# A change to a kernel

A Trainium2 kernel in raw Bass for eight cores. Each change is traced through the code before it is run; then its result is given, and at the end why.

## The inputs

From the reference program:

~~~python
D_MODEL = 1024
BATCH = 8
SEQ = 2048
DEPTH = 2
DEC_BATCH = 128
DEC_SEQ = 8
PAST_LEN = 16384
PAGE_SIZE = 128
MIX_WIDTH = D_MODEL
POOL_WIDTH = MIX_WIDTH // 2
CONV_WIDTH = MIX_WIDTH - POOL_WIDTH
POOL_WINDOWS = (2, 4, 8, 16)
N_POOL_GROUPS = len(POOL_WINDOWS)
POOL_GC = POOL_WIDTH // N_POOL_GROUPS
POOL_BUF = max(POOL_WINDOWS) - 1
CONV_K = 3
CONV_BUF = CONV_K - 1
N_CONV_HEADS = 8
D_FF = 4 * D_MODEL
PLE_DIM = 256
IN_COLS = POOL_WIDTH + 3 * CONV_WIDTH
EPS = 1e-6
kernel_name = "hybrid_pool_shortconv_decoder_step"
def setup_inputs(seed: int = 0) -> dict:
    key = jax.random.key(seed)
    ks = jax.random.split(key, 24)
    n = lambda k, s, sc=1.0: jax.random.normal(k, s, jnp.float32) * sc
    return {
        "x_prompt": n(ks[0], (BATCH, SEQ, D_MODEL)),
        "x_sample": n(ks[1], (DEC_BATCH, DEC_SEQ, D_MODEL)),
        "state_pool": n(ks[2], (DEPTH, DEC_BATCH, POOL_BUF, POOL_WIDTH)),
        "state_conv": n(ks[3], (DEPTH, DEC_BATCH, CONV_BUF, CONV_WIDTH)),
        "p_prompt": n(ks[4], (DEPTH, BATCH, SEQ, PLE_DIM)),
        "p_sample": n(ks[5], (DEPTH, DEC_BATCH, DEC_SEQ, PLE_DIM)),
        "norm_mix": 1.0 + n(ks[6], (DEPTH, D_MODEL), 0.05),
        "w_in": n(ks[7], (DEPTH, D_MODEL, IN_COLS), D_MODEL ** -0.5),
        "pool_w": n(ks[8], (DEPTH, N_POOL_GROUPS, POOL_GC, POOL_GC), POOL_GC ** -0.5),
        "pool_scale": 1.0 + n(ks[9], (DEPTH, POOL_WIDTH), 0.1),
        "conv_w": n(ks[10], (DEPTH, CONV_K, CONV_WIDTH), CONV_K ** -0.5),
        "conv_b": n(ks[11], (DEPTH, CONV_WIDTH), 0.02),
        "w_out": n(ks[12], (DEPTH, MIX_WIDTH, D_MODEL), MIX_WIDTH ** -0.5),
        "norm_mlp": 1.0 + n(ks[13], (DEPTH, D_MODEL), 0.05),
        "w_up": n(ks[14], (DEPTH, D_MODEL, D_FF), D_MODEL ** -0.5),
        "w_down": n(ks[15], (DEPTH, D_FF, D_MODEL), D_FF ** -0.5),
        "norm_ple": 1.0 + n(ks[16], (DEPTH, D_MODEL), 0.05),
        "w_ple_gate": n(ks[17], (DEPTH, D_MODEL, D_MODEL), D_MODEL ** -0.5),
        "w_ple_proj": n(ks[18], (DEPTH, PLE_DIM, D_MODEL), PLE_DIM ** -0.5),
        "norm_f": 1.0 + n(ks[19], (D_MODEL,), 0.05),
    }
~~~

## The kernel

This version passes the check below. Parts that the changes do not touch are left out, as marked.

~~~python
import numpy as np
from contextlib import ExitStack
import concourse.bass as bass
import concourse.mybir as mybir
from concourse.bass_utils import run_bass_kernel_spmd
F32 = mybir.dt.float32
BF16 = mybir.dt.bfloat16
AF = mybir.ActivationFunctionType
ALU = mybir.AluOpType
NCORES = 8
D = 1024
KT = 8
SEQ = 2048
NS = 128
NSEQ = 16
DSEQ = 8
DEPTH = 2
# ... lines 18 to 20 left out
POOL_BUF = 15
# ... lines 22 to 25 left out
TW = [512, 512, 512, 512, 128]
TOFF = [0, 512, 1024, 1536, 2048]
NTOK = SEQ + NS
NT = 5
SMP = 4
NSLOT = 9
# ... lines 32 to 38 left out
def by_tile():
    return [(c, t) for grp in ([0, SMP], [1], [2], [3]) for c in range(KT) for t in grp]
# ... lines 41 to 52 stand in the diff
    for c in range(4):
        woven += [(c, 1), (2 * c, SMP), (2 * c + 1, SMP)]
    return alone(0) + woven + alone(1)[4:] + alone(2) + alone(3)
def arrival():
    order = []
# ... lines 58 to 69 left out
    return shared(nm) and k in ((1, 3, 5) if nm[2] == 2 else (1, 4, 6))
def weight_blocks():
    out = []
    for l in range(DEPTH):
        for half in range(2):
# ... lines 75 to 81 stand in the diff
BLOCK_NO = {b: i for i, b in enumerate(BLOCKS)}
def block_of(key):
    kind, l = key[0], key[1]
    if kind == "in":
        part, g = key[2], key[3]
# ... lines 87 to 92 stand in the diff
def gathers(nm):
    return nm[2] != SMP and nm[:2] != ("mix", 0) and nm != ("fin", DEPTH - 1, 3)
# ... lines 95 to 97 left out
    return nm in (("mix", 1, SMP), ("fin", DEPTH - 1, SMP))
class Plan:
    def __init__(self):
        self.now, self.later, self.n = 0.0, [], 0
        self.bank, self.prior, self.held = {}, {}, set()
        self.next_bank, self.occupant = 0, [None] * 8
        self.steps = {}
        self.at = None
        self.slot, self.loads, self.slot_user, self.free = {}, {}, [None] * NSLOT, [True] * NSLOT
        self.before_load = {}
        self.issued, self.limit = 4, 4
        self.sums, self.rooted, self.waiting = {}, {}, {}
        self.lay_out()
    def take_bank(self, key, hold=False):
        while self.next_bank in self.held:
            self.next_bank = (self.next_bank + 1) % 8
        b = self.next_bank
        self.next_bank = (b + 1) % 8
        self.bank[key], self.prior[key], self.occupant[b] = b, self.occupant[b], key
        if hold:
            self.held.add(b)
        if key[0] in ("in", "out", "up", "down", "gate", "ple"):
            self.slot_user[self.slot[block_of(key)]] = key
        return b
    def more(self, limit=None):
        if limit is not None:
            self.limit = limit
        while self.issued < min(self.limit, len(BLOCKS)) and any(self.free):
            s = self.free.index(True)
# ... lines 127 to 133 stand in the diff
            self.free[self.slot[blk]] = True
            self.more()
    def put(self, *step):
        self.steps.setdefault(self.at, []).append(step)
# ... lines 138 to 156 left out
    def unit(self, key, t, n=KT):
        self.at = key
        self.advance(n * (TW[t] / 2400.0 + 0.0025))
    def follow(self, nm, k, wait, lag, pace, gap=1.5, then=None, head=None, slow=0.0):
        t = nm[2]
        gathered = gathers(nm)
        def square():
            self.put("sq", nm, k)
            if bunched(nm):
                if k == KT - 1:
                    self.after(lag, lambda: stat(None))
            elif reduced(nm):
                if k == KT - 1:
                    self.after(0.3, reduce)
            elif gathered:
                self.after(0.3, add)
            else:
                self.after(lag, lambda: stat(k))
        def add():
            self.put("add", nm, k)
            if k == KT - 1:
                self.after(8.7 + slow, lambda: stat(None))
# ... lines 179 to 215 left out
        self.after(wait, square)
    def lay_out(self):
        for i in range(4):
# ... lines 219 to 236 stand in the diff
    def first_half(self):
        def take(key, b):
            self.bank[key], self.prior[key], self.occupant[b] = b, self.occupant[b], key
# ... lines 240 to 257 left out
        self.at = ("first", "lead", 1)
# ... lines 259 to 263 left out
        self.at = ("first", "end", 1)
# ... lines 265 to 272 left out
        self.next_bank = 3
        self.at = ("in", 0, "b", 1, 3)
# ... lines 275 to 278 left out
        for half in in_halves(l):
# ... lines 280 to 291 left out
    def folds(self, l):
        def one(i):
            for gp in range(2):
                self.take_bank(("fold", l, i, gp))
# ... lines 296 to 318 stand in the diff
            joined = ("fin" if last else "mix", l if last else l + 1, 1) if t == SMP else None
            nm = ("fin", l, t) if last else ("mix", l + 1, t)
            self.take_bank(("gate", l, c, t))
            self.take_bank(("ple", l, c, t))
            if last:
                later = t == 3 and on_pool(c, t)
                pace = {SMP: 0.5, 1: 1.1, 2: 1.3, 3: 0.6}.get(t, 2.0)
                self.follow(nm, c, 4.4 if later else 3.0, 3.5 if t == 3 else 4.5, pace, gap=1.0 if t == 3 else 1.5, then="store", head=joined)
            else:
                pace = 0.9 if t == SMP else 2.4 if t == 3 else 2.0
                self.follow(nm, c, 3.0, 4.5, pace, gap=10.0 if t == 3 else 1.5, head=joined,
                            slow=3.0 if t == 3 else 0.0)
            self.unit(("gate", l, c, t), t, 10)
            if c % 2 and t == 3:
                self.done_with(("gate", l, c // 2))
                if c == KT - 1:
                    self.done_with(("ple", l, 0))
PLAN = Plan()
def norm_column(nm):
    return {"mix": V_NMIX + nm[1] * 8, "mlp": V_NMLP + nm[1] * 8, "ple": V_NPLE + nm[1] * 8, "fin": V_NF}[nm[0]]
class Signal:
    def __init__(self, nc, es, name, known, by=1):
        self.sem, self.name, self.by, self.n = es.enter_context(nc.semaphore(name)), name, by, 0
        self.known, self.seen = None if known is None else known[name], {}
    def up(self, key=None):
        self.n += self.by
        self.seen[key] = self.n
        return self.by
    def at(self, key):
        return 1 if self.known is None else self.known[key]
def program(known):
    nc = bass.Bass("TRN2", target_bir_lowering=False)
    dt_in = lambda name, shape: nc.dram_tensor(name, shape, F32, kind="ExternalInput").ap()
# ... lines 352 to 354 left out
    sp_in = dt_in("sp_in", [DEPTH, 128, 4, NSEQ * POOL_BUF])
    sc_in = dt_in("sc_in", [128, DEPTH, 4, NSEQ * CONV_BUF])
    p_in = dt_in("p_in", [DEPTH, 128, 2, NTOK])
# ... lines 358 to 371 left out
    plan = PLAN
    bank, steps, loads = plan.bank, plan.steps, plan.loads
    es = ExitStack()
    with es:
        sb = lambda name, shape, dt: es.enter_context(nc.sbuf_tensor(name, shape, dt))
        h = [sb(f"h{t}", [128, KT, TW[t]], F32) for t in range(NT)]
        xn = [sb(f"xn{t}", [128, KT, TW[t]], BF16) for t in range(NT)]
        fm_all = sb("fm", [128, KT * NTOK], BF16)
        fm = [fm_all[:, KT * TOFF[t]:KT * (TOFF[t] + TW[t])].rearrange("p (k n) -> p k n", k=KT) for t in range(NT)]
        ring = sb("ring", [128, NSLOT, KT * 256], BF16)
        pE = sb("pE", [128, 2176], F32)
        pT = pE[:].bitcast(BF16).rearrange("p (k n) -> p k n", k=2)
        sqf = sb("sqf", [128, 3, 512], F32)
        sqa = sb("sqa", [128, 2, 512], BF16)
        EH = sb("EH", [128, 4, NSEQ * POOL_BUF], F32)
# ... lines 387 to 397 left out
        arena = sb("arena", [128, 2600], F32)
        ps = [es.enter_context(nc.psum_tensor(f"ps{i}", [128, 512], F32)) for i in range(8)]
        af = lambda off, n: arena[:, off:off + n]
        E_T = [pE[:, i * 528:(i + 1) * 528] for i in range(4)]
# ... lines 402 to 408 stand in the diff
        stage = fm_all[:, KT * TOFF[3] + 6 * 512:KT * TOFF[3] + 8 * 512].bitcast(F32)
        first_sq = [sqf[:, i, :].bitcast(BF16)[:, j * 512:j * 512 + 512] for j in range(2) for i in range(3)]
        first_sq += [fm[t][:, k, :] for t in (2, 3) for k in (2, 3)]
        made = []
        def signal(name, by=1):
# ... lines 414 to 422 stand in the diff
        vec_in, cvh_in, eh_load, pw_in, p_load = [signal(n, 16) for n in ("vec_in", "cvh_in", "eh_load", "pw_in", "p_load")]
        st_npp, st_ncp, st_nps, st_ncs = [signal(n, 16) for n in ("st_npp", "st_ncp", "st_nps", "st_ncs")]
        st_y = [signal(f"st_y{i}", 16) for i in range(4)]
        vcol = lambda c: vec[:, c:c + 1]
        stored_before = {SMP: 0, 2: SMP, 3: 1}
        root_copy = {2: Z_T, 3: EH[:].rearrange("p a b -> p (a b)")[:, 0:512]}
# ... lines 429 to 434 stand in the diff
            name, l, t = nm
# ... lines 436 to 442 stand in the diff
            kind = key[0]
            if kind == "in":
                _, l, part, g, t = key
                if part == "u":
                    return cE, (l, g, t)
                if part == "c":
                    return cCV, (l, g, t)
# ... lines 450 to 457 stand in the diff
                _, l, c, t = key
                return (prod, (l, c, t)) if on_pool(c, t) else (hres, ("gate", l, c, t))
            if kind == "fold":
# ... lines 461 to 464 left out
        def square_place(nm, k):
            odd = gathered.index(nm) % 2
            if k == 0:
                return 2 if odd else 0
            return ((1, 0) if odd else (1, 2))[(k - 1) % 2]
# ... lines 470 to 474 left out
        u_turns, c_turns = [], []
# ... lines 476 to 488 left out
        u_before = lambda x: u_turns[u_at[x] - 4] if u_at[x] >= 4 else None
        c_before = lambda x: c_turns[c_at[x] - 2] if c_at[x] >= 2 else None
        c_last = lambda x: c_turns[c_at[x] - 1] if c_at[x] >= 1 else None
# ... lines 492 to 499 stand in the diff
        p_turns = {u: i for i, u in enumerate(p_keys)}
        last_in = lambda l: (l, 3, 3)
        def tensor_program(e):
            def bank_free(key):
                prior = plan.prior[key]
                if prior is not None and prior[0] != "warm":
                    s, at = read_by(prior)
                    e.wait_ge(s.sem, s.at(at))
            def weights_in(key, cc):
                blk = block_of(key)
                s = slot_in[plan.slot[blk]]
                e.wait_ge(s.sem, s.at(blk))
                if cc and BLOCK_NO[blk] < 4:
                    e.wait_ge(late_in[BLOCK_NO[blk]].sem, late_in[BLOCK_NO[blk]].at(blk))
            def product(key, cc, act, t, ready=None, n=KT):
                b, tw, blk = bank[key], TW[t], block_of(key)
                bank_free(key)
                for k in range(n):
                    if ready:
                        ready(k)
                    mm = e.matmul(ps[b][:, 0:tw], lhsT=wcol(blk, cc, k), rhs=act[t][:, k, :], start=k == 0, stop=k == n - 1)
                mm.then_inc(full.sem, full.up(key))
# ... lines 522 to 590 left out
            def lead(t, order):
                for i, k in order:
                    key = ("in", 0, PARTS[i], 0, t)
                    if k == 0:
                        bank_free(key)
                        if t == 0:
                            weights_in(key, 0)
                    if i == 0:
                        e.wait_ge(xnd.sem, xnd.at((("mix", 0, t), k)))
# ... lines 600 to 605 stand in the diff
                first_sums(("mix", 0, 0), k, k + 2)
                warm(1 + k // 2, (8, 8, 8, 30)[k // 2])
# ... lines 608 to 628 left out
            for l in range(DEPTH):
# ... lines 630 to 638 left out
                for c, t in by_tile():
                    key = ("out", l, c, t)
                    if t == 0:
                        e.wait_ge(fold.sem, fold.at(("fold", l, c // 2, 1)))
                    def mixed(k, t=t, c=c):
                        if c == 0:
                            if k < 4:
                                e.wait_ge(win.sem, win.at((l, k, t)))
                            else:
                                e.wait_ge(tap.sem, tap.at(("y", l, k - 4, t)))
                    product(key, c % 2, fm, t, mixed)
                    behind(key)
                for q in range(4):
                    for c, t in up_order(q):
                        key = ("up", l, q, c, t)
                        if t == 0 and c % 2 == 0:
# ... lines 655 to 668 stand in the diff
                    if t in (0, SMP) and c % 2 == 0:
                        weights_in(key, 0)
                    product(key, c % 2, xn, t, normed(("ple", l, t)) if c == 0 else None)
                    bank_free(key2)
                    if (c, t) == (0, 0):
                        weights_in(key2, 0)
                        e.wait_ge(p_load.sem, p_load.at(l))
                    for kk in range(2):
                        mm = e.matmul(ps[bank[key2]][:, 0:TW[t]], lhsT=ring[:, plan.slot[("ple", l, 0)], kk * D + c * 128:kk * D + c * 128 + 128],
# ... lines 678 to 681 left out
        def scalar_program(e):
            def take_root(nms):
                for nm in nms:
                    b, tw = bank[("stat", nm)], TW[nm[2]]
                    e.wait_ge(full.sem, full.at(("stat", nm, KT - 1 if nm[:2] == ("mix", 0) else None)))
                    e.activation(out=ps[b][:, 0:tw], in_=ps[b][:, 0:tw], func=AF.Ln, scale=1.0 / D, bias=EPS).then_inc(root.sem, root.up(("ln", nm)))
                for nm in nms:
                    b, tw = bank[("stat", nm)], TW[nm[2]]
                    e.wait_ge(root.sem, root.at(("ln", nm)))
                    if shared(nm):
                        if nm[2] == 3:
                            e.wait_ge(st_nps.sem, st_nps.at(DEPTH - 1))
                        e.activation(out=root_copy[nm[2]], in_=ps[b][:, 0:tw], func=AF.Exp, scale=-0.5).then_inc(root.sem, root.up(("copy", nm)))
                        e.wait_ge(root.sem, root.at(("copy", nm)))
                    e.activation(out=ps[b][:, 0:tw], in_=ps[b][:, 0:tw], func=AF.Exp, scale=-0.5).then_inc(root.sem, root.up(nm))
            def behind(key):
# ... lines 698 to 704 stand in the diff
                            e.activation(out=sqs[:, k, :], in_=h[t][:, k, :], func=AF.Square).then_inc(sq.sem, sq.up((nm, k)))
                            continue
                        if not gathers(nm):
                            if k == 0:
                                e.wait_ge(full.sem, full.at(("gate", DEPTH - 1, KT - 1, 0)))
                            e.activation(out=xn[0][:, k, :], in_=h[t][:, k, :], func=AF.Square).then_inc(sq.sem, sq.up((nm, k)))
                            continue
# ... lines 712 to 718 stand in the diff
                        nm, k = step[1], step[2]
                        y = yt[nm[2] % 2][:, k, :]
                        e.wait_ge(rooted.sem, rooted.at((nm, k)))
                        e.activation(out=y, in_=y, func=AF.Identity, scale=vcol(norm_column(nm) + k)).then_inc(scaled.sem, scaled.up((nm, k)))
                    elif step[0] == "fold":
                        _, l, i, gp = step
                        e.wait_ge(full.sem, full.at(step))
                        e.activation(out=ring[:, plan.slot[("out", l, i)], gp * 512:gp * 512 + 512], in_=ps[bank[step]][:], func=AF.Copy).then_inc(fold.sem, fold.up(step))
# ... lines 727 to 739 left out
            def copy_u(x):
                l, g, t = x
                b, tw = bank[("in", l, "u", g, t)], TW[t]
# ... lines 743 to 820 left out
            for l in range(DEPTH):
# ... lines 822 to 831 left out
                                behind(("in", l, "v", g, t))
                                behind(("in", l, "b", g, t))
# ... lines 834 to 860 stand in the diff
                        e.activation(out=root_copy[3][:, 0:1], in_=invcnt[:, 0:1], func=AF.Ln).then_inc(root.sem, root.up("tables"))
                    behind(key)
            behind("end")
        def vector_program(e):
            def apply(nm, k):
                name, l, t = nm
                b, tw = bank[("stat", nm)], TW[t]
# ... lines 868 to 878 left out
            def behind(key):
                for step in steps.get(key, ()):
                    if step[0] == "apply" and not applied_on_pool(step[1], step[2]):
                        apply(step[1], step[2])
                    elif step[0] == "sum":
                        nm = step[1]
                        e.wait_ge(sq.sem, sq.at((nm, KT - 2)))
                        e.tensor_reduce(out=ssum7, in_=sqs[:, 0:KT - 1, :].rearrange("p k n -> p n k"), axis=mybir.AxisListType.X, op=ALU.add).then_inc(summed.sem, summed.up())
                        e.wait_ge(sq.sem, sq.at((nm, KT - 1)))
                        e.wait_ge(summed.sem, summed.n)
                        e.tensor_tensor(out=ssum[:], in0=ssum7, in1=sqs[:, KT - 1, :], op=ALU.add).then_inc(summed.sem, summed.up(nm))
# ... lines 890 to 962 left out
            def scale_pool_w(l, src):
                e.wait_ge(pw_in.sem, pw_in.at(l))
                for g in range(4):
                    e.tensor_scalar(out=pwb[:, g, :], in0=src[:, g * 128:(g + 1) * 128], scalar1=vcol(V_PSC + l * 4 + g), scalar2=0.5 if g == 0 else 1.0,
                                    op0=ALU.mult, op1=ALU.mult).then_inc(pws.sem, pws.up(l))
# ... lines 968 to 1009 left out
            for l in range(DEPTH):
# ... lines 1011 to 1022 left out
                def residual(key, c, t):
# ... lines 1024 to 1042 stand in the diff
                    G = G_T[g_turns[key] % 2][:, 0:tw]
                    e.wait_ge(sig.sem, sig.at(key))
                    e.wait_ge(full.sem, full.at(("ple", l, c, t)))
                    if on_pool(c, t):
                        i = p_turns[key]
                        if i >= 2:
                            e.wait_ge(hpool.sem, hpool.at(p_keys[i - 2][1:]))
                        e.tensor_tensor(out=TMP_T[i % 2][:, 0:tw], in0=G, in1=ps[b2][:, 0:tw], op=ALU.mult).then_inc(prod.sem, prod.up((l, c, t)))
# ... lines 1051 to 1056 left out
        def gpsimd_program(e):
            def load(blk):
                kind, l, i = blk
                s = plan.slot[blk]
                user = plan.before_load[blk]
# ... lines 1062 to 1069 left out
            def behind(key):
                for step in steps.get(key, ()):
                    if step[0] == "add" and step[2]:
                        nm, k = step[1], step[2]
                        n = gathered.index(nm)
                        acc = sqf[:, square_place(nm, 0), :]
                        e.wait_ge(sq.sem, sq.at((nm, k)))
                        if k > 1:
                            e.wait_ge(add.sem, add.at((nm, k - 1)))
                        out = acc
                        if k == KT - 1:
                            out = sqa[:, n % 2, :]
                            if n >= 2:
                                e.wait_ge(full.sem, full.at(("stat", gathered[n - 2], None)))
                        e.tensor_tensor(out=out, in0=acc, in1=sqf[:, square_place(nm, k), :], op=ALU.add).then_inc(add.sem, add.up((nm, k)))
                    elif step[0] == "apply" and applied_on_pool(step[1], step[2]):
                        nm, k = step[1], step[2]
                        t = nm[2]
                        s = st_y[2 * (t % 2) + k // 4]
# ... lines 1089 to 1096 stand in the diff
                if was:
                    e.wait_ge(win.sem, win.at(was))
                if l == 1 and u_at[x] - u_at[(1, 0, 0)] < 4:
                    e.wait_ge(full.sem, full.at(("ple", 0, 7, 3)))
                if t == SMP:
                    if g == 0:
                        e.wait_ge(eh_load.sem, eh_load.at(l))
# ... lines 1104 to 1163 left out
            for cc in range(2):
                for i in range(4):
                    o = slice(cc * KT * 128, (cc + 1) * KT * 128)
                    _, l, n = BLOCKS[i]
# ... lines 1168 to 1177 left out
            for l in range(DEPTH):
                for half in in_halves(l):
                    for grp in in_groups(l):
                        for g in (2 * half, 2 * half + 1):
# ... lines 1182 to 1184 left out
                            for t in grp:
# ... lines 1186 to 1189 left out
                                    keep_sum((l, g, t))
                                behind(("in", l, "v", g, t))
# ... lines 1192 to 1207 stand in the diff
                        e.wait_ge(prod.sem, prod.at((l, c, t)))
                        e.tensor_tensor(out=h[t][:, c, :], in0=h[t][:, c, :], in1=TMP_T[p_turns[key] % 2][:, 0:TW[t]], op=ALU.add).then_inc(hpool.sem, hpool.up((l, c, t)))
                    behind(key)
            behind("end")
        def sync_program(e):
# ... lines 1213 to 1229 left out
            def behind(key):
                for step in steps.get(key, ()):
                    if step[0] == "store":
                        store_y(step[1])
# ... lines 1234 to 1243 left out
            for l in range(DEPTH):
                for g in range(4):
                    e.wait_ge(kE.sem, kE.at((l, g, 3)))
                e.dma_start(out=npp[l], in_=carryE[:, :, 1:POOL_BUF + 1]).then_inc(st_npp.sem, st_npp.up(l))
                e.wait_ge(kCV.sem, kCV.at((l, 3, 3)))
                e.dma_start(out=ncp[l], in_=carryCV[:]).then_inc(st_ncp.sem, st_ncp.up(l))
                e.wait_ge(eh_out.sem, eh_out.at((l, 3, SMP)))
# ... lines 1251 to 1260 stand in the diff
            for s in [st_npp, st_ncp, st_nps, st_ncs] + st_y:
                e.wait_ge(s.sem, s.n)
        block = es.enter_context(nc.Block())
        @block.tensor
        def _(e):
            tensor_program(e)
        @block.scalar
        def _(e):
            scalar_program(e)
        @block.vector
        def _(e):
            vector_program(e)
        @block.gpsimd
        def _(e):
            gpsimd_program(e)
        @block.sync
        def _(e):
            sync_program(e)
    return nc, {s.name: s.seen for s in made}
def build():
    _, counts = program(None)
# ... lines 1282 to 1318 left out
    R = res.results
# ... lines 1320 to 1328 left out
~~~

## The check

Each version is built for the chip and then run in the instruction-level simulator with its race detector on. The run must end, and the outputs must be finite and agree with the reference within bounds. A version can fail by a data race, a semaphore race, a deadlock, NaN or inf, wrong values, a read of memory that it has not written, or a refusal by the build. The simulator fills memory that was never written with NaN and refuses most reads of bytes that still belong to an earlier tile.

## Change 1, to the kernel above

~~~diff
--- before.py
+++ after.py
@@ -41,12 +41,38 @@
 def by_column():
     return [(c, t) for c in range(KT) for t in range(NT)]
 def up_order(q):
+    rest = [(c, t) for j in range(0 if q else 2, 4) for t in (0, 1, SMP, 2, 3) for c in (2 * j, 2 * j + 1)]
     if q:
-        return by_column()
-    return [(c, t) for wave in ([0, SMP, 1], [2], [3]) for c in range(4) for t in wave] + \
-           [(c, t) for c in range(4, KT) for t in range(NT)]
-def down_order(q):
-    return by_tile() if q == 3 else by_column()
+        return rest
+    return [(c, t) for wave in ([0, SMP, 1], [2], [3]) for c in range(4) for t in wave] + rest
+PAIRS = ((0, 1), (2, 3))
+PRODUCTS = (1, 5, 6, 2, 7, 3, 4)
+CHAIN = {1: "a", 6: "a", 7: "a", 4: "a", 5: "b", 3: "b", 2: "e"}
+ADDED_TO = {1: (0, 0), 2: (0, 0), 6: (0, 1), 3: (0, 1), 4: (1, 0), 5: (1, 1), 7: (1, 1)}
+COMPLETES = {2: (0, 0), 3: (0, 1), 4: (1, 0), 7: (1, 1)}
+SUM_OF = {5: 1, 6: 2, 7: 3, 3: 4}
+def down_keys(l, q):
+    out = []
+    for pr in range(2):
+        for two in ((0, 1), (2, 3)):
+            out += [("prod", l, q, pr, mp, i) for i in PRODUCTS for mp in two]
+        if pr == 0:
+            out += [("down", l, q, c, SMP) for c in range(KT)]
+    return out
+def completed(key):
+    if key[0] == "down":
+        return key[3], key[4]
+    _, l, q, pr, mp, i = key
+    if i not in COMPLETES:
+        return None
+    dm, dt = COMPLETES[i]
+    return 2 * mp + dm, PAIRS[pr][dt]
+def completing(l, q):
+    return {completed(key): key for key in down_keys(l, q) if completed(key)}
+def feature(nm, k):
+    if nm[0] != "ple" or nm[2] in (1, 3, SMP):
+        return k
+    return [c for c, t in (completed(key) for key in down_keys(nm[1], 3) if completed(key)) if t == nm[2]][k]
 def gate_order(l):
     alone = lambda t: [(c, t) for c in range(KT)]
     woven = []
@@ -75,7 +101,9 @@
             out += [("in", l, part * 2 + half) for part in (0, 2, 3, 1)]
         out += [("out", l, i) for i in range(4)]
         for q in range(4):
-            out += [("up", l, q * 4 + i) for i in range(4)] + [("down", l, q * 4 + i) for i in range(4)]
+            out += [("up", l, q * 4 + i) for i in range(4)]
+            out += [("sum", l, j) for j in range(1, 5)] if q == 0 else []
+            out += [("down", l, q * 4 + i) for i in range(4)]
         out += [("ple", l, 0)] + [("gate", l, i) for i in range(4)]
     return out
 BLOCKS = weight_blocks()
@@ -87,6 +115,8 @@
         return ("in", l, {"u": 0, "b": 1, "c": 2, "v": 3}[part] * 2 + g // 2)
     if kind in ("up", "down"):
         return (kind, l, key[2] * 4 + key[3] // 2)
+    if kind == "prod":
+        return ("down", l, key[2] * 4 + key[4])
     if kind == "ple":
         return ("ple", l, 0)
     return (kind, l, key[2] // 2)
@@ -100,7 +130,7 @@
     def __init__(self):
         self.now, self.later, self.n = 0.0, [], 0
         self.bank, self.prior, self.held = {}, {}, set()
-        self.next_bank, self.occupant = 0, [None] * 8
+        self.next_bank, self.occupant, self.open = 0, [None] * 8, set()
         self.steps = {}
         self.at = None
         self.slot, self.loads, self.slot_user, self.free = {}, {}, [None] * NSLOT, [True] * NSLOT
@@ -109,7 +139,7 @@
         self.sums, self.rooted, self.waiting = {}, {}, {}
         self.lay_out()
     def take_bank(self, key, hold=False):
-        while self.next_bank in self.held:
+        while self.next_bank in self.held or self.next_bank in self.open:
             self.next_bank = (self.next_bank + 1) % 8
         b = self.next_bank
         self.next_bank = (b + 1) % 8
@@ -127,7 +157,8 @@
             blk = BLOCKS[self.issued]
             self.slot[blk], self.free[s] = s, False
             self.before_load[blk] = self.slot_user[s]
-            self.loads.setdefault(self.at, []).append(blk)
+            if blk[0] != "sum":
+                self.loads.setdefault(self.at, []).append(blk)
             self.issued += 1
     def done_with(self, *blks):
         for blk in blks:
@@ -219,18 +250,10 @@
             self.slot[BLOCKS[i]], self.free[i] = i, False
         for l in range(DEPTH):
             self.in_stage(l)
-            self.res_stage("out", l, None, by_tile(), "mlp", 0.6)
+            self.out_stage(l)
             for q in range(4):
                 self.up_stage(l, q)
-                if q == 3:
-                    self.res_stage("down", l, q, down_order(q), "ple", 1.7)
-                else:
-                    for c, t in down_order(q):
-                        key = ("down", l, q, c, t)
-                        self.take_bank(key)
-                        self.unit(key, t)
-                        if t == SMP and c % 2:
-                            self.done_with(block_of(key))
+                self.down_stage(l, q)
             self.gate_stage(l)
         self.at = "end"
         self.drain()
@@ -296,23 +319,55 @@
                 self.put("fold", l, i, gp)
         for i in range(4):
             self.after(2.0 + 2.5 * i, lambda i=i: one(i))
-    def res_stage(self, kind, l, q, order, norm, pace3):
-        for c, t in order:
-            key = (kind, l, c, t) if q is None else (kind, l, q, c, t)
+    def out_stage(self, l):
+        for c, t in by_tile():
+            key = ("out", l, c, t)
             self.take_bank(key)
-            self.follow((norm, l, t), c, 0.0, 5.0, pace3 if t == 3 else 1.0)
+            self.follow(("mlp", l, t), c, 0.0, 5.0, 0.6 if t == 3 else 1.0)
             self.unit(key, t)
             if t == 3 and c % 2:
                 self.done_with(block_of(key))
     def up_stage(self, l, q):
-        for c, t in up_order(q):
+        for i, (c, t) in enumerate(up_order(q)):
             key = ("up", l, q, c, t)
             self.take_bank(key)
             self.unit(key, t)
             if q == 0 and (c, t) == (3, 3):
                 self.done_with(("up", l, 0), ("up", l, 1))
-            elif t == SMP and c % 2 and (q or c > 3):
+            elif t == 3 and c % 2 and (q or c > 3):
                 self.done_with(block_of(key))
+            if i >= len(up_order(q)) - 20 and i % 5 == 4:
+                self.put("sums", l, q, 3 - (len(up_order(q)) - 1 - i) // 5)
+    def down_stage(self, l, q):
+        done = {t: 0 for t in range(NT)}
+        for key in down_keys(l, q):
+            small = key[0] == "down"
+            if small:
+                self.take_bank(key)
+            else:
+                _, _, _, pr, mp, i = key
+                chain = ("chain", l, q, pr, mp, CHAIN[i])
+                if i in (1, 5, 2):
+                    self.open.add(self.take_bank(chain))
+                if i in (4, 3, 2):
+                    self.open.discard(self.bank[chain])
+                self.slot_user[self.slot[block_of(key)]] = key
+                if i in SUM_OF:
+                    self.slot_user[self.slot[("sum", l, SUM_OF[i])]] = key
+            self.at = key
+            if q == 3 and completed(key):
+                c, t = completed(key)
+                if t in (0, 2, SMP):
+                    self.follow(("ple", l, t), done[t], 0.0, 5.0, 1.0)
+                    done[t] += 1
+                if key[0] == "prod" and mp == 3 and i == 4:
+                    for k in range(KT):
+                        self.follow(("ple", l, t + 1), k, 0.5 + 1.3 * k, 5.0, 2.0)
+            self.unit(key, SMP if small else 0, KT if small else 4)
+            if not small and pr == 1 and i == 4:
+                self.done_with(block_of(key))
+                if q == 3 and mp == 3:
+                    self.done_with(*[("sum", l, j) for j in range(1, 5)])
     def gate_stage(self, l):
         last = l == DEPTH - 1
         for c, t in gate_order(l):
@@ -323,10 +378,10 @@
             if last:
                 later = t == 3 and on_pool(c, t)
                 pace = {SMP: 0.5, 1: 1.1, 2: 1.3, 3: 0.6}.get(t, 2.0)
-                self.follow(nm, c, 4.4 if later else 3.0, 3.5 if t == 3 else 4.5, pace, gap=1.0 if t == 3 else 1.5, then="store", head=joined)
+                self.follow(nm, c, max(3.0, 10.7 - 0.86 * c) if t == 0 else 4.4 if later else 3.0, 3.5 if t == 3 else 4.5, pace, gap=1.0 if t == 3 else 1.5, then="store", head=joined)
             else:
                 pace = 0.9 if t == SMP else 2.4 if t == 3 else 2.0
-                self.follow(nm, c, 3.0, 4.5, pace, gap=10.0 if t == 3 else 1.5, head=joined,
+                self.follow(nm, c, max(3.0, 10.7 - 0.86 * c) if t == 0 else 3.0, 4.5, pace, gap=10.0 if t == 3 else 1.5, head=joined,
                             slow=3.0 if t == 3 else 0.0)
             self.unit(("gate", l, c, t), t, 10)
             if c % 2 and t == 3:
@@ -402,7 +457,11 @@
         T_T = [af(0, 528), af(528, 528)]
         CV_T = [af(1056, 516), af(1572, 516)]
         Z_T = af(2088, 512)
-        R_T = [af(0, 512), af(512, 512), af(1024, 512), af(1536, 512)]
+        in_pE, in_arena = pE[:].bitcast(BF16), arena[:].bitcast(BF16)
+        in_EH = EH[:].rearrange("p a b -> p (a b)").bitcast(BF16)
+        TOK1 = [in_pE[:, 0:2048], in_arena[:, 0:2048]]
+        TOK2 = [in_pE[:, 2048:4096], in_arena[:, 2048:4096]]
+        TOK4 = [in_arena[:, 4096:5120], in_EH[:, 0:1024]]
         G_T = [af(0, 512), af(512, 512)]
         TMP_T = [af(1024, 512), af(1536, 512)]
         yt = [fm_all[:, i * 8192:(i + 1) * 8192].bitcast(F32).rearrange("p (k n) -> p k n", k=KT) for i in range(2)]
@@ -414,9 +473,9 @@
             made.append(Signal(nc, es, name, known, by))
             return made[-1]
         full = signal("full")
-        sq, root, cE, cCV, zf, relu, sig, fold, scaled = [signal(n) for n in ("sq", "root", "cE", "cCV", "zf", "relu", "sig", "fold", "scaled")]
-        sqv, xnd, cvp, win, tap, hres, fsq, prod, pws, summed = [signal(n) for n in ("sqv", "xnd", "cvp", "win", "tap", "hres", "fsq", "prod", "pws", "summed")]
-        const, add, eh_in, eh_out, kE, kS, kCV, cvh, hpool, rooted = [signal(n) for n in ("const", "add", "eh_in", "eh_out", "kE", "kS", "kCV", "cvh", "hpool", "rooted")]
+        sq, root, cE, cCV, zf, relu, fsq, sig, fold, scaled = [signal(n) for n in ("sq", "root", "cE", "cCV", "zf", "relu", "fsq", "sig", "fold", "scaled")]
+        sqv, xnd, cvp, win, tap, hres, tsum, prod, pws, summed = [signal(n) for n in ("sqv", "xnd", "cvp", "win", "tap", "hres", "tsum", "prod", "pws", "summed")]
+        const, add, eh_in, eh_out, kE, kS, kCV, cvh, hpool, rooted, wsum = [signal(n) for n in ("const", "add", "eh_in", "eh_out", "kE", "kS", "kCV", "cvh", "hpool", "rooted", "wsum")]
         slot_in = [signal(f"slot{i}", 16) for i in range(NSLOT)]
         late_in = [signal(f"late{i}", 16) for i in range(4)]
         x_in = [[signal(f"x{t}_{i}", 16) for i in range(n)] for t, n in enumerate((4, 4, 2, 2, 1))]
@@ -429,6 +488,16 @@
         def wcol(blk, cc, k):
             o = (cc * KT + k) * 128 if blk[0] == "in" else k * 256 + cc * 128
             return ring[:, plan.slot[blk], o:o + 128]
+        def weight_part(blk, cc, half):
+            return ring[:, plan.slot[blk], :].rearrange("p (k c n) -> p k c n", k=KT, c=2)[:, 4 * half:4 * half + 4, cc, :]
+        def weight_sum(l, j, mp):
+            return ring[:, plan.slot[("sum", l, j)], mp * 512:mp * 512 + 512]
+        def token_sum(j, pr, k, n=1):
+            if j == 3:
+                return fm[PAIRS[pr][1]][:, k:k + n, :].rearrange("p k n -> p (k n)")
+            if j == 4:
+                return TOK4[k // 2][:, k % 2 * 512:k % 2 * 512 + n * 512]
+            return (TOK1 if j == 1 else TOK2)[pr][:, k * 512:k * 512 + n * 512]
         def x_part(t, k):
             return x_in[t][k * len(x_in[t]) // KT]
         def norm_input(nm, k):
@@ -436,7 +505,7 @@
             if name == "mlp":
                 return hres, ("out", l, k, t)
             if name == "ple":
-                return hres, ("down", l, 3, k, t)
+                return hres, completing(l, 3)[feature(nm, k), t]
             lg = l if name == "fin" else l - 1
             return (hpool, (lg, k, t)) if on_pool(k, t) else (hres, ("gate", lg, k, t))
         def read_by(key):
@@ -450,8 +519,10 @@
                 return (cvp, (l, g, t)) if part == "v" else (tap, ("y", l, g, t))
             if kind in ("out", "down"):
                 return hres, key
+            if kind == "chain":
+                return hres, ("prod",) + key[1:5] + ({"a": 4, "b": 3, "e": 2}[key[5]],)
             if kind == "up":
-                return relu, key
+                return fsq, key
             if kind == "gate":
                 return sig, key
             if kind == "ple":
@@ -492,8 +563,6 @@
         e_tok = lambda T: T[:, 0:NSEQ * ER].rearrange("p (s r) -> p s r", r=ER)
         cv_tok = lambda T: T[:, 0:NSEQ * CR].rearrange("p (s r) -> p s r", r=CR)
         rows = lambda T: T.rearrange("p (s r) -> p s r", r=DSEQ)
-        up_turns = {u: i for i, u in enumerate([("up", l, q, c, t) for l in range(DEPTH) for q in range(4) for c, t in up_order(q)])}
-        up_keys = list(up_turns)
         g_keys = [("gate", l, c, t) for l in range(DEPTH) for c, t in gate_order(l)]
         g_turns = {u: i for i, u in enumerate(g_keys)}
         p_keys = [u for u in g_keys if on_pool(u[2], u[3])]
@@ -600,6 +669,41 @@
                     mm = e.matmul(ps[bank[key]][:, 0:512], lhsT=wcol(block_of(key), 0, k), rhs=xn[t][:, k, :], start=k == 0, stop=k == KT - 1)
                     if k == KT - 1:
                         mm.then_inc(full.sem, full.up(key))
+            def share(key):
+                _, l, q, pr, mp, i = key
+                lo, hi = PAIRS[pr]
+                blk, b = block_of(key), bank[("chain", l, q, pr, mp, CHAIN[i])]
+                first = i in (1, 5, 2)
+                if first:
+                    bank_free(("chain", l, q, pr, mp, CHAIN[i]))
+                else:
+                    before = ("prod", l, q, pr, mp, {6: 1, 7: 6, 4: 7, 3: 5}[i])
+                    e.wait_ge(hres.sem, hres.at(before))
+                if pr == 0:
+                    if i == 1:
+                        weights_in(key, 0)
+                    if i in SUM_OF:
+                        e.wait_ge(wsum.sem, wsum.at((l, q, mp, SUM_OF[i])))
+                if mp == 0:
+                    if i in (1, 2):
+                        e.wait_ge(fsq.sem, fsq.at(("up", l, q, 3 if i == 1 else 7, lo)))
+                    elif i == 3:
+                        e.wait_ge(fsq.sem, fsq.at(("up", l, q, 7, hi)))
+                    else:
+                        e.wait_ge(tsum.sem, tsum.at((l, q, pr, {5: 1, 6: 2, 7: 3, 4: 4}[i], 1)))
+                for k in range(4):
+                    if i in SUM_OF:
+                        w = weight_sum(l, SUM_OF[i], mp)[:, k * 128:k * 128 + 128]
+                    else:
+                        w = weight_part(blk, 1 if i == 4 else 0, 0 if i == 1 else 1)[:, k, :]
+                    if i == 1:
+                        act = fm[lo][:, k, :]
+                    elif i in (2, 3):
+                        act = fm[lo if i == 2 else hi][:, 4 + k, :]
+                    else:
+                        act = token_sum({5: 1, 6: 2, 7: 3, 4: 4}[i], pr, k)
+                    mm = e.matmul(ps[b][:], lhsT=w, rhs=act, start=first and k == 0, stop=k == 3, skip_group_check=True)
+                mm.then_inc(full.sem, full.up(key))
             e.wait_ge(const.sem, const.at("ones"))
             warm(0, 56)
             for k in range(0, KT, 2):
@@ -655,14 +759,14 @@
                             weights_in(key, 0)
                         product(key, c % 2, xn, t, normed(("mlp", l, t)) if q == 0 and c == 0 else None)
                         behind(key)
-                    for c, t in down_order(q):
-                        key = ("down", l, q, c, t)
-                        if t == 0 and c % 2 == 0:
-                            weights_in(key, 0)
-                        def squared(k, t=t, c=c):
+                    for key in down_keys(l, q):
+                        if key[0] == "prod":
+                            share(key)
+                        else:
+                            c = key[3]
                             if c == 0:
-                                e.wait_ge(fsq.sem, fsq.at(("up", l, q, k, t)))
-                        product(key, c % 2, fm, t, squared)
+                                e.wait_ge(fsq.sem, fsq.at(("up", l, q, KT - 1, SMP)))
+                            product(key, c % 2, fm, SMP)
                         behind(key)
                 for c, t in gate_order(l):
                     key, key2 = ("gate", l, c, t), ("ple", l, c, t)
@@ -698,7 +802,7 @@
                 for step in steps.get(key, ()):
                     if step[0] == "sq":
                         nm, k = step[1], step[2]
-                        t = nm[2]
+                        t, c = nm[2], feature(nm, k)
                         s, at = norm_input(nm, k)
                         e.wait_ge(s.sem, s.at(at))
                         if t == SMP:
@@ -712,7 +816,7 @@
                         freed = square_freed(nm, k)
                         if freed:
                             e.wait_ge(add.sem, add.at(freed))
-                        e.activation(out=sqf[:, square_place(nm, k), :], in_=h[t][:, k, :], func=AF.Square).then_inc(sq.sem, sq.up((nm, k)))
+                        e.activation(out=sqf[:, square_place(nm, k), :], in_=h[t][:, c, :], func=AF.Square).then_inc(sq.sem, sq.up((nm, k)))
                     elif step[0] == "root":
                         take_root(plan.rooted[step[1]])
                     elif step[0] == "scale":
@@ -834,27 +938,25 @@
                 for c, t in by_tile():
                     behind(("out", l, c, t))
                 for q in range(4):
-                    for c, t in up_order(q):
-                        key = ("up", l, q, c, t)
-                        b, tw, i = bank[key], TW[t], up_turns[key]
-                        e.wait_ge(full.sem, full.at(key))
-                        if q == 0 and i % (4 * 40) == 0:
-                            e.wait_ge(tap.sem, tap.at(("y",) + last_in(l)))
-                            e.wait_ge(kCV.sem, kCV.at(last_in(l)))
-                        if i >= 4:
-                            e.wait_ge(fsq.sem, fsq.at(up_keys[i - 4]))
-                        e.activation(out=R_T[i % 4][:, 0:tw], in_=ps[b][:, 0:tw], func=AF.Relu).then_inc(relu.sem, relu.up(key))
+                    order = [("up", l, q, c, t) for c, t in up_order(q)]
+                    for key, ahead in zip([None] + order, order + [None]):
+                        if ahead:
+                            e.wait_ge(full.sem, full.at(ahead))
+                            x = ps[bank[ahead]][:, 0:TW[ahead[4]]]
+                            e.activation(out=x, in_=x, func=AF.Relu).then_inc(relu.sem, relu.up(ahead))
+                        if key:
+                            _, _, _, c, t = key
+                            e.wait_ge(relu.sem, relu.at(key))
+                            e.activation(out=fm[t][:, c, :], in_=ps[bank[key]][:, 0:TW[t]], func=AF.Square).then_inc(fsq.sem, fsq.up(key))
+                            behind(key)
+                    for key in down_keys(l, q):
                         behind(key)
-                    for c, t in down_order(q):
-                        behind(("down", l, q, c, t))
                 for c, t in gate_order(l):
                     key = ("gate", l, c, t)
                     b, tw, i = bank[key], TW[t], g_turns[key]
                     e.wait_ge(full.sem, full.at(key))
                     if i >= 2:
                         e.wait_ge(prod.sem, prod.at(g_keys[i - 2][1:]))
-                    if (c, t) == (0, 0):
-                        e.wait_ge(fsq.sem, fsq.at(("up", l, 3, 7, SMP)))
                     e.activation(out=G_T[i % 2][:, 0:tw], in_=ps[b][:, 0:tw], func=AF.Sigmoid).then_inc(sig.sem, sig.up(key))
                     if key == g_keys[-1]:
                         e.wait_ge(st_nps.sem, st_nps.at(DEPTH - 1))
@@ -1024,19 +1126,55 @@
                     e.wait_ge(full.sem, full.at(key))
                     e.tensor_tensor(out=h[t][:, c, :], in0=h[t][:, c, :], in1=ps[bank[key]][:, 0:TW[t]], op=ALU.add).then_inc(hres.sem, hres.up(key))
                     behind(key)
+                def token_sums(q, pr, j, js):
+                    lo, hi = PAIRS[pr]
+                    k = 2 * (j % 2)
+                    block = lambda t, half: fm[t][:, 4 * half + k:4 * half + k + 2, :].rearrange("p k n -> p (k n)")
+                    T = lambda i: token_sum(i, pr, k, 2)
+                    for i in js:
+                        if i == 1:
+                            if pr == 0 and q == 0 and k == 0:
+                                e.wait_ge(kE.sem, kE.at((l, 3, 3)))
+                                e.wait_ge(eh_out.sem, eh_out.at((l, 3, SMP)))
+                                e.wait_ge(kCV.sem, kCV.at(last_in(l)))
+                                e.wait_ge(kS.sem, kS.at((l, 3, 2)))
+                            e.wait_ge(fsq.sem, fsq.at(("up", l, q, k + 1, hi)))
+                            a, b, op = block(hi, 0), block(lo, 0), ALU.subtract
+                        elif i == 3:
+                            e.wait_ge(fsq.sem, fsq.at(("up", l, q, 4 + k + 1, hi)))
+                            a, b, op = block(hi, 1), block(hi, 0), ALU.subtract
+                        elif i == 2:
+                            e.wait_ge(tsum.sem, tsum.at((l, q, pr, 1, k // 2)))
+                            a, b, op = block(hi, 1), T(1), ALU.subtract
+                        else:
+                            if pr == 0 and q == 0 and k == 2:
+                                e.wait_ge(st_nps.sem, st_nps.at(l))
+                            e.wait_ge(tsum.sem, tsum.at((l, q, pr, 2, k // 2)))
+                            a, b, op = block(lo, 1), T(2), ALU.subtract
+                        e.tensor_tensor(out=T(i), in0=a, in1=b, op=op).then_inc(tsum.sem, tsum.up((l, q, pr, i, k // 2)))
                 for c, t in by_tile():
                     residual(("out", l, c, t), c, t)
                 for q in range(4):
                     for c, t in up_order(q):
-                        key = ("up", l, q, c, t)
-                        R = R_T[up_turns[key] % 4][:, 0:TW[t]]
-                        e.wait_ge(relu.sem, relu.at(key))
-                        e.tensor_tensor(out=fm[t][:, c, :], in0=R, in1=R, op=ALU.mult).then_inc(fsq.sem, fsq.up(key))
+                        behind(("up", l, q, c, t))
+                        if q == 0 and l + 1 < DEPTH and (c, t) == (0, 0):
+                            scale_pool_w(l + 1, Z_T)
+                        if c % 2 and t in (1, 3):
+                            pr, j = t // 2, c // 2
+                            token_sums(q, pr, j, (1,) if j < 2 else (3, 2, 4) if pr == 0 else (3, 2))
+                    for key in down_keys(l, q):
+                        if key[0] == "down":
+                            residual(key, key[3], SMP)
+                            continue
+                        _, _, _, pr, mp, i = key
+                        dm, dt = ADDED_TO[i]
+                        x = h[PAIRS[pr][dt]][:, 2 * mp + dm, :]
+                        e.wait_ge(full.sem, full.at(key))
+                        e.tensor_tensor(out=x, in0=x, in1=ps[bank[("chain", l, q, pr, mp, CHAIN[i])]][:], op=ALU.add).then_inc(hres.sem, hres.up(key))
                         behind(key)
-                    if q == 2 and l + 1 < DEPTH:
-                        scale_pool_w(l + 1, Z_T)
-                    for c, t in down_order(q):
-                        residual(("down", l, q, c, t), c, t)
+                        if (pr, mp, i) == (0, 3, 4):
+                            for j in range(2):
+                                token_sums(q, 1, j, (4,))
                 for c, t in gate_order(l):
                     key = ("gate", l, c, t)
                     tw, b2 = TW[t], bank[("ple", l, c, t)]
@@ -1089,8 +1227,26 @@
                         e.wait_ge(root.sem, root.at(("copy", nm)))
                         e.wait_ge(s.sem, s.at(stored_before[t]))
                         e.tensor_tensor(out=yt[t % 2][:, k, :], in0=h[t][:, k, :], in1=root_copy[t], op=ALU.mult).then_inc(rooted.sem, rooted.up((nm, k)))
+                    elif step[0] == "sums":
+                        weight_sums(*step[1:])
                 for blk in loads.get(key, ()):
                     load(blk)
+            def weight_sums(l, q, mp):
+                blk = ("down", l, 4 * q + mp)
+                s = slot_in[plan.slot[blk]]
+                e.wait_ge(s.sem, s.at(blk))
+                square = lambda j: weight_sum(l, j, mp).rearrange("p (k n) -> p k n", k=4)
+                a11, a12, a21, a22 = [weight_part(blk, cc, half) for cc in range(2) for half in range(2)]
+                for j, a, b, op in ((1, a21, a22, ALU.add), (2, square(1), a11, ALU.subtract), (3, a11, a21, ALU.subtract), (4, a12, square(2), ALU.subtract)):
+                    if q == 0:
+                        user = plan.before_load[("sum", l, j)]
+                        e.wait_ge(full.sem, full.at(user))
+                    else:
+                        i = {1: 5, 2: 6, 3: 7, 4: 3}[j]
+                        e.wait_ge(full.sem, full.at(("prod", l, q - 1, 1, mp, i)))
+                    if j in (2, 4):
+                        e.wait_ge(wsum.sem, wsum.at((l, q, mp, j // 2)))
+                    e.tensor_tensor(out=square(j), in0=a, in1=b, op=op).then_inc(wsum.sem, wsum.up((l, q, mp, j)))
             def head_u(x):
                 l, g, t = x
                 was = u_before(x)
@@ -1192,16 +1348,14 @@
                                 behind(("in", l, "b", g, t))
                 for c, t in by_tile():
                     behind(("out", l, c, t))
-                for x in u_turns:
-                    if x[0] == l and x[1] == 3:
-                        e.wait_ge(win.sem, win.at(x))
-                e.wait_ge(cE.sem, cE.at(last_in(l)))
-                e.dma_start(out=pT, in_=p_in[l]).then_inc(p_load.sem, p_load.up(l))
                 for q in range(4):
                     for c, t in up_order(q):
                         behind(("up", l, q, c, t))
-                    for c, t in down_order(q):
-                        behind(("down", l, q, c, t))
+                    for key in down_keys(l, q):
+                        behind(key)
+                        if key == ("prod", l, 3, 0, 3, 4):
+                            e.wait_ge(full.sem, full.at(key))
+                            e.dma_start(out=pT, in_=p_in[l]).then_inc(p_load.sem, p_load.up(l))
                 for c, t in gate_order(l):
                     key = ("gate", l, c, t)
                     if on_pool(c, t):
@@ -1251,10 +1405,10 @@
                 e.dma_start(out=nps[l], in_=EH[:]).then_inc(st_nps.sem, st_nps.up(l))
                 e.dma_start(out=ncs[l], in_=CVH[:, l]).then_inc(st_ncs.sem, st_ncs.up(l))
                 if l + 1 < DEPTH:
-                    e.wait_ge(st_nps.sem, st_nps.at(l))
-                    e.dma_start(out=EH[:], in_=sp_in[l + 1]).then_inc(eh_load.sem, eh_load.up(l + 1))
                     e.wait_ge(tap.sem, tap.at(("y",) + last_in(l)))
                     e.dma_start(out=Z_T, in_=pool_w[l + 1].rearrange("p a b -> p (a b)")).then_inc(pw_in.sem, pw_in.up(l + 1))
+                    e.wait_ge(full.sem, full.at(("prod", l, 3, 1, 3, 4)))
+                    e.dma_start(out=EH[:], in_=sp_in[l + 1]).then_inc(eh_load.sem, eh_load.up(l + 1))
             for c, t in gate_order(DEPTH - 1):
                 behind(("gate", DEPTH - 1, c, t))
             behind("end")
~~~

### Trace

1. Hunks in diff order.
 - `up_order`, `down_keys`, `completed`, `feature`: new orders. Seven products per (token pair, column block `mp`) replace the plain down products for the four 512 tiles; SMP stays plain.
 - `weight_blocks`: four `("sum", l, j)` slots after the q=0 up blocks. `take_bank` skips `open` banks.
 - Plan: `out_stage`, `down_stage`, a `sums` step in `up_stage`, later mix/fin squares for t=0.
 - Buffers: `R_T` goes; `TOK1/2/4` lie over pE, arena and EH. Signals `tsum` (vector) and `wsum` (gpsimd) are new; `fsq` moves to ACT.
 - Tensor: `share`. ACT: Relu in place in PSUM, then Square into `fm`. Vector: `token_sums` and partial adds. Gpsimd: `weight_sums`, later `p_in` load. Sync: Z_T load before EH load.

2. Is the algebra right? Weights give S1=A21+A22, S2=S1−A11, S3=A11−A21, S4=A12−S2. Tokens give T1=B12−B11, T2=B22−T1, T3=B22−B12, T4=B21−T2. Chain a holds P1, then +P6, +P7, +P4; b holds P5, then +P3; e holds P2. `ADDED_TO` puts P1 and P2 in C11; P1+P6 and P5+P3 in C12; P5 and P1+P6+P7 in C22; P1+P6+P7+P4 in C21. This is Winograd's form with T4's sign flipped to suit the plus. The unpack order (cc, then half) yields a11, a12, a21, a22, matching `weight_part`.

3. Accumulation after a mid-chain read. The first matmul has `start=first and k == 0`; later ones add. The Trainium skill's PSUM page allows a synchronised read of a partial sum, and warns that another `first_mm` in the same bank clears the bits. `self.open` keeps a and b banks away from other keys until i=4 and i=3. With two `mp` at a time, four banks stay open, e is released at once, and others rotate. A collision between vector's read and the next product is closed by `e.wait_ge(hres.sem, hres.at(before))` with {6:1, 7:6, 4:7, 3:5}. The next owner waits through `read_by` for chain: 4, 3 or 2, the last read of each.

4. Does vector's repeated add into one `x` need a wait? C11: P2 follows P1. PE issued 6 only after hres of 1, and 2 is after 6, so vector's wait on full(2) covers it. C12: 3 follows 7, which waited hres(6). C22: 7 waited hres(6), after 5. These read-after-writes are ordered by those chain waits.

5. Can gpsimd wait for a weight block it has not yet loaded? `behind` runs steps before `loads`, so a load at the same key would hang. Slots in q=0: up 4 + sum 4 + down0 = 9. i=19, (3,3), frees two: down1, down2. i=29 frees one: down3. Sums fall at i=24 (mp0), 29 (mp1), 34 (mp2), 39 (mp3); each load precedes. For q≥1: up(q,0) is issued at the previous i=39, the freed downs bring up 1..3 and down0, then i=9 gives down1, 19 down2, 29 down3. Each again precedes its sum. The limit passed to `more` is on unseen lines.

6. Sum slot reuse. q=0 waits full of `before_load`; q≥1 waits `("prod", l, q - 1, 1, mp, i)` with i=5,6,7,3, the last reader. j=2 and j=4 wait `wsum` of j/2, so S1 and S2 are written before being read. Reloading a down slot after gpsimd read it: PE waited on all four `wsum` values at pr=0, and the load waits a later product.

7. Token sums. Sizes: pE is 4352 bf16 columns against 4096 used; arena 5200 against 5120; EH 1920 against 1024. T1 for k=0,2 comes at j=0,1; then j=2,3 give (3,2,4) or (3,2). T3 overwrites fm[hi] blocks 0..3 on the same access pattern, after T1 read them; no product reads B12 itself. PE's waits on half 1 of `tsum` cover half 0, issued earlier on vector with increments in order. T4 of pair 1 reuses T4 of pair 0: vector has just waited full of ("prod",…,0,3,4), the last reader.

8. Overlay starts. TOK4[0] covers arena 2048:2560, so part of CV_T and Z_T. `scale_pool_w(l + 1, Z_T)` now runs at up (0,0) of q=0, before any T4 write, and the Z_T load waits only on tap. EH is guarded by `st_nps.at(l)` at k=2; the EH load now waits full of the last product. pE and arena are guarded by kE, eh_out, kCV, kS, and vector's own win and tap are covered by its waits on full of the out products, which PE issued after waiting for win and tap. Exactly what kS (3,2) marks is on unseen lines. `p_in` overwrites pE after full of ("prod", l, 3, 0, 3, 4), the final pair-0 product; pair 1 uses no pE.

9. `fm` across quarters: ACT squares into fm for q+1 only after full of that up product, which PE issues after the earlier down products. Relu to Square has `relu.at(key)`; bank reuse now waits `fsq`. The removed gate wait on fsq guarded arena from R_T; full(gate) now stands after every PE read of TOK.

10. Could ACT's one-ahead loop hang? A step behind up K now follows full(K+1). The tight case is mlp tile 3, needed at i=16. With the default gap of 1.5, the last of eight applies at pace 0.6 comes 5.7 µs after the root, more than three 1.73 µs units, and the passing code already needed the applies behind i≤15. The root is therefore not behind i=15 itself.

11. Do ple squares of tiles 1 and 2 interleave in the three `sqf` places? Tile 1's k=7 is at 0.5+9.1=9.6 µs from the start of the last pair-0 product. Tile 2's first square follows one product (0.8633), eight SMP products (3.5733) and six products (5.18): 9.6167 µs. It is later by 0.017 µs, so the listing stays sequential. Tile 3's k=7 is at 9.6 and mix t=0 starts at 0.863+10.7=11.56. The `10.7 - 0.86 * c` term serves this.

12. Square inputs: `feature` maps tiles 0 and 2 to completion order 0,2,1,3,4,6,5,7, and `norm_input` waits that key; tiles 1 and 3 use k with 3 or 7 as completion. SMP keeps k.

13. Legality: gpsimd touches SBUF only, vector has one PSUM input, and ACT writes fp32 to PSUM. Each matmul is 512 columns.

14. No ordering hole was found. What remains is bf16 rounding of S and T, which raises error moderately against an unseen bound, and the unseen lines of steps 5 and 8. The riskiest access is PE adding into a bank vector has just read, closed by `hres.at(before)`. The forecast is a pass.

Verdict before the run: it passes the check (chance of passing: 78 in 100).

### Result

The version passed the check. It also gave the right result on a Trainium2 chip.

## Why change 1 passed

A near version deadlocked:

~~~text
DeadlockException: Deadlock detected!
simulate(): machine quiescent with 5 timeline(s) still parked — deadlock:
  Core 0: PL waits for ACT, ACT waits for PL.
  Core 0: PL is stuck at I-16373 (EventSemaphore, just before kernel.py:1215): sq (Sem101) is 69 and must be >= 71. ACT I-11072 (Activation, kernel.py:812) would add 1, but comes 1 instruction after I-11071, where ACT is stuck; 197 more instructions would add to it.
  Core 0: ACT is stuck at I-11071 (EventSemaphore, just before kernel.py:812): add (Sem122) is 29 and must be >= 41. PL I-16374 (TensorTensor, kernel.py:1215) would add 1, but comes 1 instruction after I-16373, where PL is stuck; 131 more instructions would add to it.
[cut]
~~~

From that version to this one (the hunks that bear on the fault; 3 others are left out):

~~~diff
--- before.py
+++ after.py
@@ -71,5 +71,5 @@
     return {completed(key): key for key in down_keys(l, q) if completed(key)}
 def feature(nm, k):
-    if nm[0] != "ple" or nm[2] == SMP:
+    if nm[0] != "ple" or nm[2] in (1, 3, SMP):
         return k
     return [c for c, t in (completed(key) for key in down_keys(nm[1], 3) if completed(key)) if t == nm[2]][k]
@@ -355,6 +358,10 @@
             if q == 3 and completed(key):
                 c, t = completed(key)
-                self.follow(("ple", l, t), done[t], 0.0, 5.0, 1.7 if t == 3 else 1.0)
-                done[t] += 1
+                if t in (0, 2, SMP):
+                    self.follow(("ple", l, t), done[t], 0.0, 5.0, 1.0)
+                    done[t] += 1
+                if key[0] == "prod" and mp == 3 and i == 4:
+                    for k in range(KT):
+                        self.follow(("ple", l, t + 1), k, 0.5 + 1.3 * k, 5.0, 2.0)
             self.unit(key, SMP if small else 0, KT if small else 4)
             if not small and pr == 1 and i == 4:
@@ -372,8 +379,8 @@
                 later = t == 3 and on_pool(c, t)
                 pace = {SMP: 0.5, 1: 1.1, 2: 1.3, 3: 0.6}.get(t, 2.0)
-                self.follow(nm, c, 4.4 if later else 3.0, 3.5 if t == 3 else 4.5, pace, gap=1.0 if t == 3 else 1.5, then="store", head=joined)
+                self.follow(nm, c, max(3.0, 10.7 - 0.86 * c) if t == 0 else 4.4 if later else 3.0, 3.5 if t == 3 else 4.5, pace, gap=1.0 if t == 3 else 1.5, then="store", head=joined)
             else:
                 pace = 0.9 if t == SMP else 2.4 if t == 3 else 2.0
-                self.follow(nm, c, 3.0, 4.5, pace, gap=10.0 if t == 3 else 1.5, head=joined,
+                self.follow(nm, c, max(3.0, 10.7 - 0.86 * c) if t == 0 else 3.0, 4.5, pace, gap=10.0 if t == 3 else 1.5, head=joined,
                             slow=3.0 if t == 3 else 0.0)
             self.unit(("gate", l, c, t), t, 10)
~~~

The riskiest place is the three `sqf` buffers shared by the square sums. ACT waits `add` before reusing one; Pool waits `sq` before each add. Both queues run in listed order, so one norm's reuse wait on `add` must not stand before another's squares that Pool needs first. In the near version both tiles of a pair were followed as columns completed: `COMPLETES` has products 2 and 4 finish the first tile, 7 and 3 the second, and `PRODUCTS` issues them as 2, 7, 3, 4, so the second tile's squares fell among the first's.

The message shows the cycle: Pool needs `sq` 71 and has 69; ACT, one instruction before its next square, needs `add` 41 and has 29, and Pool's next add stands behind its wait. Four mlp tiles of seven adds give 28, so this is the first ple pair, with one add done. By `square_place`, with the pair's first tile even in `gathered`, the second tile's first square takes the place of the first tile's k = 6; in completion order that add is the pair's 13th, and 28 + 13 is 41. Pool's next add needs the second tile's k = 1, two squares past 69, which is 71. `square_freed`, which names the wait, is left out, but both counts fit.

Here `if t in (0, 2, SMP)` follows the first tile alone, and the second starts at `0.5 + 1.3 * k` after the pair's last product begins. Its last square falls at 9.6, tile 2's first at 9.6167. `max(3.0, 10.7 - 0.86 * c)` puts the next norm's first square at about 11.56, after tile 3's 9.6. `feature` then reads tiles 1 and 3 in column order. The rule, in-order queues with crossed waits, comes from the code and message. Each hunk alone was not run.

The trace in hindsight. The forecast was right, and step 11 decided it: it recounts correctly to 9.6, 9.6167 and 11.56, and the margin is only about 0.017 µs. A false step: 13, "Each matmul is 512 columns"; the `share` matmuls are, but the SMP down products use `TW[SMP]`, 128. Step 10 rested on left-out lines of `follow` and on what the earlier kernel needed; steps 5 and 8 rested on the unseen limit and on the left-out `kS`. The pass and the right chip result settle those doubts, and the rounding doubt of step 14, for the inputs run.

To carry over. When a change reorders which tile's columns complete first, list the shared scratch buffers' producer and consumer steps in queue order, and check that one group's reuse wait does not stand before another's squares that the consumer needs first.
